# A change to a kernel

A Trainium2 kernel in raw Bass. Each change is traced through the code before it is run; then its result is given, and at the end why.

## The inputs

From the reference program:

~~~python
D_MODEL = 1024
BATCH = 1
SEQ = 256
DEPTH = 2
ATTN_HEAD_DIM = 64
ATTN_HEADS = D_MODEL // (2 * ATTN_HEAD_DIM)
ATTN_WIDTH = ATTN_HEADS * 2 * ATTN_HEAD_DIM
Q_BLOCK = 128
NUM_BUCKETS = 32
MAX_EXACT = NUM_BUCKETS // 2
MAX_DISTANCE = 128
SSD_D_INNER = 2 * D_MODEL
SSD_HEAD_DIM = 64
SSD_HEADS = SSD_D_INNER // SSD_HEAD_DIM
SSD_GROUPS = 4
SSD_D_STATE = 128
SSD_CONV = 4
SSD_CHUNK = 128
SSD_CONV_DIM = SSD_D_INNER + 2 * SSD_GROUPS * SSD_D_STATE
SSD_IN_DIM = 2 * SSD_D_INNER + 2 * SSD_GROUPS * SSD_D_STATE + SSD_HEADS
FFN_DIM = D_MODEL * 7 // 2
N_EXPERTS = 8
TOP_K = 2
NORM_EPS = 1e-6
kernel_name = "hybrid_diffattn_ssd_moe"
_drawn_inputs = setup_inputs
def setup_inputs(seed: int = 0) -> dict:
    key = jax.random.key(seed)
    ks = iter(jax.random.split(key, 40))
    n_even = (DEPTH + 1) // 2
    n_odd = DEPTH // 2
    def nrm(shape, scale):
        return jax.random.normal(next(ks), shape, jnp.float32) * scale
    def gain(shape):
        return 1.0 + nrm(shape, 0.02)
    dt0 = jnp.exp(jax.random.uniform(next(ks), (n_odd, SSD_HEADS), jnp.float32)
                  * (math.log(0.1) - math.log(0.001)) + math.log(0.001))
    dt_bias = dt0 + jnp.log(-jnp.expm1(-dt0))
    a_log = jnp.log(jax.random.uniform(next(ks), (n_odd, SSD_HEADS), jnp.float32, minval=1.0, maxval=16.0))
    return {
        "x": nrm((BATCH, SEQ, D_MODEL), 1.0),
        "rel_bias": nrm((NUM_BUCKETS, ATTN_HEADS), 0.5),
        "norm_mix": gain((DEPTH, D_MODEL)),
        "norm_ffn": gain((DEPTH, D_MODEL)),
        "attn_w_in": nrm((n_even, D_MODEL, 3 * ATTN_WIDTH), D_MODEL ** -0.5),
        "attn_q_gain": gain((n_even, ATTN_HEAD_DIM)),
        "attn_k_gain": gain((n_even, ATTN_HEAD_DIM)),
        "attn_lambda": nrm((n_even, 4, ATTN_HEAD_DIM), 0.1),
        "attn_subln": gain((n_even, 2 * ATTN_HEAD_DIM)),
        "attn_w_out": nrm((n_even, ATTN_WIDTH, D_MODEL), ATTN_WIDTH ** -0.5),
        "ffn_w_gate": nrm((n_even, D_MODEL, FFN_DIM), D_MODEL ** -0.5),
        "ffn_w_up": nrm((n_even, D_MODEL, FFN_DIM), D_MODEL ** -0.5),
        "ffn_w_down": nrm((n_even, FFN_DIM, D_MODEL), FFN_DIM ** -0.5),
        "ssd_w_in": nrm((n_odd, D_MODEL, SSD_IN_DIM), D_MODEL ** -0.5),
        "ssd_conv_w": nrm((n_odd, SSD_CONV, SSD_CONV_DIM), SSD_CONV ** -0.5),
        "ssd_conv_b": nrm((n_odd, SSD_CONV_DIM), 0.02),
        "ssd_dt_bias": dt_bias,
        "ssd_a_log": a_log,
        "ssd_d": gain((n_odd, SSD_HEADS)),
        "ssd_norm": gain((n_odd, SSD_D_INNER)),
        "ssd_w_out": nrm((n_odd, SSD_D_INNER, D_MODEL), SSD_D_INNER ** -0.5),
        "moe_router": nrm((n_odd, D_MODEL, N_EXPERTS), D_MODEL ** -0.5),
        "moe_w_gate": nrm((n_odd, N_EXPERTS, D_MODEL, FFN_DIM), D_MODEL ** -0.5),
        "moe_w_up": nrm((n_odd, N_EXPERTS, D_MODEL, FFN_DIM), D_MODEL ** -0.5),
        "moe_w_down": nrm((n_odd, N_EXPERTS, FFN_DIM, D_MODEL), FFN_DIM ** -0.5),
    }
def setup_inputs(seed=0):
    import zlib
    import numpy as np
    out = dict(_drawn_inputs(seed))
    spreads = {}
    factors = {}
    for name, (base, spread) in spreads.items():
        noise = np.random.default_rng([zlib.crc32(name.encode()), seed]).standard_normal(out[name].shape)
        drawn = base * np.exp(spread * noise) if base else spread * noise
        out[name] = __import__('jax').numpy.asarray(drawn.astype(out[name].dtype))
    for name, factor in factors.items():
        out[name] = (out[name] * factor).astype(out[name].dtype)
    return out
~~~

## The kernel

This version passes the check below. Parts that the changes do not touch are left out, as marked.

~~~python
import math
from contextlib import ExitStack
import numpy as np
import concourse.bass as bass
from concourse import mybir
F32 = mybir.dt.float32
F32R = mybir.dt.float32r
I32 = mybir.dt.int32
ALU = mybir.AluOpType
ACT = mybir.ActivationFunctionType
AX_X = mybir.AxisListType.X
P = 128
D = 1024
KD = D // P
T = 256
TT = T // P
HEADS = 8
HD = 64
F = 3584
NC_F = F // 512
DI = 2048
GROUPS = 4
NSTATE = 128
SH = 32
HPG = SH // GROUPS
E = 8
SLOTS = 96
PASSES = 3
JOBS = E * PASSES
LAMBDA_INIT = 0.8 - 0.6 * math.exp(0.0)
EPS = 1e-6
MASKED = -1e30
BUCKETS = 32
DENSE_RING = 3
RING = 7
SPLITS = 4
QUARTER = 1024
SLOT = 4096
CONSTS = {}
_at = 0
for _name, _n in (("ident", 128), ("anti", 128), ("mean_d", 128), ("mean_hd", 128), ("mean_v", 128),
                  ("mean_g", 128), ("upto", 128), ("before", 128), ("ones", 128), ("slot_no", SLOTS),
                  ("rank_of", E), ("eps", 1), ("one", 1), ("odd_even", 128), ("pair_of", 16), ("token", 2)):
    CONSTS[_name] = (_at, _at + _n)
    _at += _n
NCONST = _at
NORM_MIX, NORM_FFN, CONV_B, SSD_NORM, SUBLN, Q_GAIN, K_GAIN = 0, 16, 32, 56, 72, 73, 74
ROWS_B = 75
NDIST = 2 * P + P - 1
def constants():
    c = np.zeros((P, NCONST), np.float32)
    i = np.arange(P)
    def put(name, v):
        a, b = CONSTS[name]
        c[:, a:b] = v
    put("ident", np.eye(P))
    put("anti", np.eye(P)[::-1])
    put("mean_d", 1.0 / D)
    put("mean_hd", (i[:, None] // HD == i[None, :] // HD) / HD)
    put("mean_v", 1.0 / P)
    put("mean_g", 1.0 / (DI // GROUPS))
    put("upto", i[:, None] <= i[None, :])
    put("before", i[:, None] < i[None, :])
    put("ones", 1.0)
    put("slot_no", np.arange(SLOTS)[None, :])
    put("rank_of", (E - np.arange(E))[None, :])
    put("eps", EPS)
    put("one", 1.0)
    put("odd_even", i[:, None] % 2 == i[None, :] // HD)
    put("pair_of", i[:, None] // 2 == np.arange(16)[None, :])
    put("token", i[:, None] + P * np.arange(2)[None, :])
    dist = 255 - np.arange(NDIST)
    n = np.maximum(dist, 0)
    exact = BUCKETS // 2
    large = exact + (np.log(np.maximum(n, 1).astype(np.float32) / np.float32(exact)) / np.float32(math.log(128 / exact))
                     * np.float32(BUCKETS - exact)).astype(np.int32)
    bucket = np.where(n < exact, n, np.minimum(large, BUCKETS - 1))
    hot = np.zeros((BUCKETS + 1, NDIST), np.float32)
    for j in range(NDIST):
        hot[BUCKETS if dist[j] < 0 else bucket[j], j] = 1.0
    return c, hot
N_ROWS, N_MISC = 9, 3
def conv_block(i):
    return 16 + 2 * i if i < 4 else 2 * i - 8
class Chain:
    def __init__(self, eng, sem):
        self.eng, self.sem, self.n = eng, sem, 0
    def link(self, ins):
        self.n += 1
        ins.then_inc(self.sem, 1)
        self.eng.wait_ge(self.sem, self.n)
class Banks:
    def __init__(self, full, free, tile_end):
        self.full, self.free, self.tile_end = full, free, tile_end
        self.count, self.fulls = [0] * 8, [0] * 8
        self.at = {}
    def plan(self, name, bank, tile=None):
        self.at[name] = (bank, self.count[bank], self.fulls[bank], tile)
        self.count[bank] += 1
        self.fulls[bank] += tile is None
    def claim(self, pe, name):
        b, k = self.at[name][:2]
        if k:
            pe.wait_ge(self.free[b], k)
    def finish(self, ins, name):
        assert self.at[name][3] is None
        ins.then_inc(self.full[self.at[name][0]], 1)
    def ready(self, eng, name):
        b, _, k, tile = self.at[name]
        if tile:
            self.tile_end(eng, tile)
        else:
            eng.wait_ge(self.full[b], k + 1)
    def release(self, ins, name):
        ins.then_inc(self.free[self.at[name][0]], 1)
    def released(self, eng, name):
        b, k = self.at[name][:2]
        eng.wait_ge(self.free[b], k + 1)
ROWS_AT, MEAN_AT = 1, 3
RAW_SCALE_AT = {4 * t + 4: t for t in range(4)}
SQUARES_AT = {4 * t + 5: t for t in range(4)}
QK_MEAN_AT = {4 * t + 6: t for t in range(4)}
QK_SCALE_AT = {7: 0, 11: 1, 16: 2, 19: 3}
QK_MEAN_BANK = [6, 6, 0, 2]
SCORES_AT = {12: 0, 13: 1, 14: 2, 15: 3, 20: 4, 21: 5, 22: 6, 23: 7}
WEIGHTS_AT = {at + 1: h for at, h in SCORES_AT.items()}
TURN_AT = {at + 2: h for at, h in SCORES_AT.items()}
V_AT = {20: 0, 24: 1}
VALUES_AT = {21: 0, 22: 1, 25: 2, 26: 3}
O_MEAN_AT = {at + 1: b for at, b in VALUES_AT.items()}
O_SCALE_AT = {at + 2: b for at, b in VALUES_AT.items()}
VALUES_BANK = [1, 7, 4, 5]
O_MEAN_BANK = [0, 0, 6, 6]
def dense_tiles():
    tiles = []
    for t in range(2):
        tiles += [("attn_q", t), ("attn_k", t)]
    tiles += [("attn_v", 0), ("attn_v", 1), ("attn_out", 0), ("attn_out", 1)]
    for c in range(NC_F):
        tiles += [("ffn_gate", c), ("ffn_up", c)]
        if c:
            tiles.append(("ffn_down", c - 1))
    tiles.append(("ffn_down", NC_F - 1))
    tiles += [("ssd_b", 0), ("ssd_c", 0)] + [("ssd_x", t) for t in range(4)] + [("ssd_z", t) for t in range(4)]
    tiles += [("ssd_out", t) for t in range(4)]
    return tiles
def expert_tiles():
    tiles = []
    for c in range(NC_F):
        tiles += [("gate", c), ("up", c)]
        if c:
            tiles.append(("down", c - 1))
    tiles.append(("down", NC_F - 1))
    return tiles
def hybrid_trunk(nc, x, rel_bias, norm_mix, norm_ffn, attn_w_in, attn_q_gain, attn_k_gain, attn_lambda,
                 attn_subln, attn_w_out, ffn_w_gate, ffn_w_up, ffn_w_down, ssd_w_in, ssd_conv_w, ssd_conv_b,
                 ssd_dt_bias, ssd_a_log, ssd_d, ssd_norm, ssd_w_out, moe_router, moe_w_gate, moe_w_up,
                 moe_w_down, const, hot, out):
    DT = dense_tiles()
    DENSE = {name: n for n, name in enumerate(DT)}
    ND = len(DT)
    ET = expert_tiles()
    EXPERT = {name: m for m, name in enumerate(ET)}
    NE = len(ET)
    assert NE % RING == 0
    with ExitStack() as ctx:
        def sb(name, shape, dt=F32):
            return ctx.enter_context(nc.sbuf_tensor(name, shape, dt))
        def sem(name):
            return ctx.enter_context(nc.semaphore(name))
        cst = sb("cst", [P, NCONST])
        colA = sb("colA", [P, 96])
        colB = sb("colB", [P, 80])
        rows = sb("rows", [P, 2, P])
        dcol = sb("dcol", [P, 16])
        small = sb("small", [P, 64])
        rstd = sb("rstd", [P, T + TT])
        relb = sb("relb", [BUCKETS + 1, HEADS])
        flag = sb("flag", [P, 4], I32)
        tables = sb("tables", [P, 768])
        split_mem = sb("split_mem", [P, SPLITS * 2 * QUARTER + 3 * 2048], F32R)
        wsplit = split_mem[:, 0:SPLITS * 2 * QUARTER].rearrange("p (s a b) -> p s a b", s=SPLITS, a=2)
        def act_parts(at, *shape):
            names = " ".join("abcd"[:len(shape)])
            at += SPLITS * 2 * QUARTER
            return split_mem[:, at:at + int(np.prod(shape))].rearrange(
                f"p ({names}) -> p {names}", **{"abcd"[i]: n for i, n in enumerate(shape)})
        h2 = act_parts(0, 2, KD, T)
        in2 = [act_parts(at, 2, 4, T) for at in (4096, 0, 2048)]
        hTg = act_parts(2048, 2, KD, SLOTS)
        ehidT = act_parts(2048 + 1536, 2, 2, 4, SLOTS)
        HEAD = KD * T
        SLOT_AT = 3 * HEAD
        mem = sb("mem", [P, SLOT_AT + RING * SLOT])
        xT = mem[:, 0:HEAD].rearrange("p (k t) -> p k t", k=KD)
        sqT = mem[:, 4 * HEAD:5 * HEAD].rearrange("p (k t) -> p k t", k=KD)
        def slot_mem(s):
            return mem[:, SLOT_AT + s * SLOT:SLOT_AT + (s + 1) * SLOT]
        DENSE_SLOT = [4, 5, 6]
        EXPERT_SLOT = [3, 0, 1, 2, 4, 5, 6]
        def carve(spec, region, at, end):
            got = []
            for shape in spec:
                n = int(np.prod(shape))
                v = region[:, at:at + n]
                if len(shape) > 1:
                    names = " ".join("abc"[:len(shape)])
                    v = v.rearrange(f"p ({names}) -> p {names}", **{"abc"[i]: s for i, s in enumerate(shape)})
                got.append(v)
                at += n
            assert at <= end, (at, end)
            return got
        LAYER = (mem, HEAD, SLOT_AT + 3 * SLOT)
        qT, kT, V, oT, bias, A, L, lam_in, st, sqb, rq = carve(
            [(HEADS, T), (HEADS, T), (TT, D), (HEADS, T), (HEADS, T), (2, 384), (2, 2 * 384), (4 * HD,), (2, 16),
             (2, 512), (2, 512)], *LAYER)
        hid, sg = carve([(2, 4 * T), (4, 512)], *LAYER)
        hid = hid.rearrange("p b (f t) -> p b f t", f=4)
        (xsT, BT, CT, xd, xw, Bn, cbm, stS, dec, eC, cvb, wdt, dtv, dta, da, acs, w0, alog, rg) = carve(
            [(16, T), (4, T), (4, T), (2, 2 * 512), (2, 512), (2, P), (2, 2 * P), (2, 512), (4, 512), (2, 512),
             (2, 512), (KD, SH), (TT, SH), (TT, SH), (TT, SH), (TT, SH), (SH,), (2, SH), (2, T)], *LAYER)
        zr = slot_mem(3).rearrange("p (b t) -> p b t", b=16)
        xr = slot_mem(3)[:, 2048:4096].rearrange("p (b n) -> p b n", b=4)
        xin = slot_mem(3)[:, 0:TT * D].rearrange("p (a b) -> p a b", a=TT)
        AT = slot_mem(3)[:, 0:HEADS * 384].rearrange("p (h n) -> p h n", h=HEADS)
        onehot, ubias = tables[0:BUCKETS + 1, 0:NDIST], tables[0:HEADS, 384:384 + NDIST]
        scratch = nc.dram_tensor("bias_by_distance", (HEADS, 512), F32).ap()
        h_rows = nc.dram_tensor("h_rows", (T, D), F32).ap()
        xnat, hrow, ynat = carve([(TT, D), (D,), (D,)], mem, HEAD, SLOT_AT)
        gain_row = ynat
        ehid, esg, Pm = carve([(512,), (2, 512), (TT, SLOTS)], mem, 0, HEAD)
        lg, oh, tw, rj, cj, router, lower, beats = carve(
            [(TT, E), (4, TT * E), (12, TT * E), (TT, JOBS + 1), (TT, JOBS + 2), (KD, E), (E, E), (TT * E, 2, E)],
            tables, 0, 768)
        next_token, this_token = flag[0:SLOTS, 2:3], flag[0:SLOTS, 3:4]
        next_weight, this_weight = small[0:SLOTS, 41:42], small[0:SLOTS, 42:43]
        next_rate, this_rate = small[0:SLOTS, 43:44], small[0:SLOTS, 44:45]
        squared = small[:, 46:48]
        dense_in_slot = [sum(1 for n in range(1, ND) if DENSE_SLOT[n % DENSE_RING] == s) for s in range(RING)]
        def weights_landed(eng, n, q):
            slot = DENSE_SLOT[n % DENSE_RING]
            if n == 0:
                eng.wait_ge(in_first[q], 16)
            elif q == 0:
                eng.wait_ge(landed[slot], 16 * (n // DENSE_RING + (0 if slot == DENSE_SLOT[0] else 1)))
        def expert_landed(eng, tile, job):
            m = EXPERT[tile]
            s = EXPERT_SLOT[m % RING]
            eng.wait_ge(landed[s], job * (16 * NE // RING) + 16 * (dense_in_slot[s] + m // RING + 1))
            return view(tile[0], s)
        def quarter(w, q):
            n = w.shape[1] // 4
            return w[:, n * q:n * (q + 1), :]
        def C(name, n=P):
            a, b = CONSTS[name]
            return cst[0:n, a:b]
        bank = [ctx.enter_context(nc.psum_tensor(f"bank{b}", [P, 512], F32)) for b in range(8)]
        full = [sem(f"full{b}") for b in range(8)]
        free = [sem(f"free{b}") for b in range(8)]
        w_hi, w_lo = sem("w_hi"), sem("w_lo")
        w_used = sem("w_used")
        def dense_tile_end(eng, tile):
            eng.wait_ge(w_used, 4 * DENSE[tile] + 4)
        B = Banks(full, free, dense_tile_end)
        DENSE_NORM = {("attn_out", 1): 1, ("ffn_down", NC_F - 1): 2}
        CONV_TILES = [("ssd_b", 0), ("ssd_c", 0)] + [("ssd_x", t) for t in range(4)]
        CORE_AT = {("ssd_x", 3): 0, ("ssd_z", 0): 1, ("ssd_z", 1): 2, ("ssd_z", 2): 3}
        B.plan("mix", 2)
        for i in range(4):
            B.plan(("x", i), 4 + i)
        B.plan("rowsB", 4), B.plan("rowsA", 5), B.plan("dcol", 6), B.plan("ubias", 7)
        B.plan(("ms", 0), 6)
        for at in range(28):
            if at in QK_MEAN_AT:
                for hf in range(2):
                    B.plan(("qk_ms", 2 * QK_MEAN_AT[at] + hf), QK_MEAN_BANK[QK_MEAN_AT[at]] + hf)
            if at in SCORES_AT:
                for m in range(2):
                    B.plan(("s", SCORES_AT[at], m), 4 + m)
            if at in TURN_AT:
                B.plan(("at", TURN_AT[at]), 6)
            if at in VALUES_AT:
                B.plan(("o", VALUES_AT[at]), VALUES_BANK[VALUES_AT[at]])
            if at in O_MEAN_AT:
                B.plan(("o_ms", O_MEAN_AT[at]), O_MEAN_BANK[O_MEAN_AT[at]])
            if at % 4 == 0 and at < 24:
                t = at // 4
                for hf in range(2):
                    if t < 4:
                        B.plan(("qk", 2 * t + hf), 2 * (t % 2) + hf, ("attn_k" if t % 2 else "attn_q", t // 2))
                    else:
                        B.plan(("v", 2 * t - 8 + hf), 2 * (t % 2) + hf, ("attn_v", t - 4))
        for b in range(4):
            B.plan(("attn_acc", b), b, ("attn_out", 1) if b == 3 else None)
        B.plan(("ms", 1), 0)
        for c in range(NC_F):
            for hf in range(2):
                B.plan(("g", c, hf), 4 + hf, ("ffn_gate", c)), B.plan(("u", c, hf), 6 + hf, ("ffn_up", c))
        for b in range(4):
            B.plan(("ffn_acc", b), b, ("ffn_down", NC_F - 1) if b == 3 else None)
        B.plan(("ms", 2), 0), B.plan("dt", 1), B.plan("acs", 2)
        for i in range(10):
            B.plan(("conv", i), 4 + i % 4, CONV_TILES[i // 2])
        for g in range(GROUPS):
            B.plan(("xn", g, 0), 7), B.plan(("cb", g), 6), B.plan(("xn", g, 1), 4 if g else 1)
            if g:
                B.plan(("z", g - 1, 0), 0, ("ssd_z", g - 1)), B.plan(("z", g - 1, 1), 3, ("ssd_z", g - 1))
            else:
                B.plan(("conv", 10), 0, CONV_TILES[5]), B.plan(("conv", 11), 3, CONV_TILES[5])
            B.plan(("state", g), 1)
            for half in range(2):
                for c in range(TT):
                    B.plan(("ab", g, half, c), 4 + 2 * half + c)
            for half in range(2):
                B.plan(("y", g, half), 1 + half)
        B.plan(("z", 3, 0), 6, ("ssd_z", 3)), B.plan(("z", 3, 1), 7, ("ssd_z", 3))
        for g in range(GROUPS):
            B.plan(("y_ms", g), 4 + g)
        for b in range(4):
            B.plan(("ssd_acc", b), b, ("ssd_out", 3) if b == 3 else None)
        XNAT_BANK = {0: 5, 2: 6, 1: 7, 3: 0}
        B.plan("logits", 4)
        for i, b in XNAT_BANK.items():
            B.plan(("xnat", i), b)
        B.plan("rank", 2), B.plan("list0", 7)
        dense_uses = list(B.count)
        J = Banks(full, free, None)
        for c in range(NC_F):
            J.plan(("g", c), c % 2), J.plan(("hidT", c), 6)
        J.plan(("gather", 0), 1), J.plan(("gather", 1), 3)
        J.plan("list", 7)
        USES = list(J.count)
        BASE = list(dense_uses)
        FULL_BASE = list(B.fulls)
        for b in (1, 3):
            BASE[b] += 1
            FULL_BASE[b] += 1
        WQ = 4 * ND
        EXPERT_BUFFER = [(WQ + i) % SPLITS for i in range(SPLITS)]
        def tile_finished(eng, tile, job):
            eng.wait_ge(w_used, job * 4 * NE + (WQ + 4 * EXPERT[tile] + 4))
        def job_ready(eng, name, job):
            b = J.at[name][0]
            alone = [n for n, (bb, *_) in J.at.items() if bb == b and n[0] != "g"]
            eng.wait_ge(full[b], job * len(alone) + (FULL_BASE[b] + alone.index(name) + 1))
        def job_claim(eng, name, job):
            b, k = J.at[name][:2]
            eng.wait_ge(free[b], job * USES[b] + (BASE[b] + k))
        def job_released(eng, name, job):
            b, k = J.at[name][:2]
            eng.wait_ge(free[b], job * USES[b] + (BASE[b] + k + 1))
        def gather_ready(eng, half, job):
            b = 1 + 2 * half
            assert USES[3] == 1 and FULL_BASE[b]
            eng.wait_ge(full[b], job + FULL_BASE[b])
        landed = [sem(f"landed{s}") for s in range(RING)]
        h_hi, h_lo = sem("h_hi"), sem("h_lo")
        in_hi, in_lo = sem("in_hi"), sem("in_lo")
        in_x, in_const, in_rows, in_misc, in_lam = (sem(n) for n in ("in_x", "in_const", "in_rows", "in_misc", "in_lam"))
        in_bias, in_scratch, in_dt, in_router = sem("in_bias"), sem("in_scratch"), sem("in_dt"), sem("in_router")
        dve_step, act_step = sem("dve_step"), sem("act_step")
        ones_set = sem("ones_set")
        relb_set = sem("relb_set")
        sq_ready = sem("sq_ready")
        sum_ready = sem("sum_ready")
        in_ident, in_mix = sem("in_ident"), sem("in_mix")
        in_first = [sem(f"in_first{q}") for q in range(4)]
        qk_done = sem("qk_done")
        gate_silu_done, gate_scaled = sem("gate_silu_done"), sem("gate_scaled")
        wdt_ready = sem("wdt_ready")
        taps_done = sem("taps_done")
        router_ready, in_gain_row, rows_ready = sem("router_ready"), sem("in_gain_row"), sem("rows_ready")
        token_rate, rate_ready = sem("token_rate"), sem("rate_ready")
        rstd_ready = sem("rstd_ready")
        h_ready = sem("h_ready")
        qk_sq, qk_rstd = sem("qk_sq"), sem("qk_rstd")
        lam_dot, lam_exp, lam_ready = sem("lam_dot"), sem("lam_exp"), sem("lam_ready")
        logit_ready, p_ready, attn_ready = sem("logit_ready"), sem("p_ready"), sem("attn_ready")
        o_sq, o_rstd, o_ready, o_hi, o_lo = sem("o_sq"), sem("o_rstd"), sem("o_ready"), sem("o_hi"), sem("o_lo")
        sp_abs, sp_ln, a_exp, da_ready, w0_arg, w0_ready = (sem(n) for n in (
            "sp_abs", "sp_ln", "a_exp", "da_ready", "w0_arg", "w0_ready"))
        conv_first, conv_out = sem("conv_first"), sem("conv_out")
        xw_ready, arg1_ready, dec_ready, m_ready, ce_ready = (sem(n) for n in (
            "xw_ready", "arg1_ready", "dec_ready", "m_ready", "ce_ready"))
        cbm_ready = sem("cbm_ready")
        z_silu, gated, y_sq, y_sum, y_rstd, y_ready = (sem(n) for n in ("z_silu", "gated", "y_sq", "y_sum", "y_rstd", "y_ready"))
        top_diff, top_exp, sel_ready, flag_ready = (sem(n) for n in ("top_diff", "top_exp", "sel_ready", "flag_ready"))
        place_ready = sem("place_ready")
        list_ready, this_ready = sem("list_ready"), sem("this_ready")
        in_h_rows, in_hrow = sem("in_h_rows"), sem("in_hrow")
        summed = sem("summed")
        hg_hi = sem("hg_hi")
        hid_hi = sem("hid_hi")
# ... lines 394 to 396 left out
        def cols(w, c0):
            return w[:, c0:c0 + 512].rearrange("(k p) n -> p k n", p=P)
        def rws(w, t):
            return w[512 * t:512 * (t + 1), :].rearrange("(k p) n -> p k n", p=P)
        W_IN = ssd_w_in[0]
        SOURCE = {
# ... lines 403 to 410 left out
        def view(kind, s):
            by_rows = kind.endswith("out") or kind.endswith("down")
            return slot_mem(s).rearrange("p (k n) -> p k n", k=4 if by_rows else KD)
        def expert_source(kind, c, e):
            if kind == "down":
                w = moe_w_down.rearrange("o e (c k p) n -> (o e) c p k n", k=4, p=P)
                return w[bass.ds(e, 1), c].rearrange("a p k n -> (a p) k n")
            w = (moe_w_gate if kind == "gate" else moe_w_up).rearrange("o e (k p) n -> (o e) p k n", p=P)
            return w[bass.ds(e, 1), :, :, 512 * c:512 * (c + 1)].rearrange("a p k n -> (a p) k n")
        block = ctx.enter_context(nc.Block())
        def row_input(tile):
            kind, t = tile
            if kind == "ffn_down":
                return in2[0 if t < NC_F - 1 else 2], t
            return in2[t % 3], NC_F + t
        @block.sync
        def _(sp):
# ... lines 428 to 471 left out
            with sp.If(more > 0):
                with sp.Fori(1, PASSES) as p:
                    with sp.Fori(0, E) as e:
                        job_tiles(e, p * E + e, False)
# ... lines 476 to 526 left out
            def add_rows(job):
                pool.wait_ge(y_ready_e, 2 * (job + 2))
                if job:
                    pool.wait_ge(summed, 16 * (job + 1))
                pool.indirect_dma_start(out[0], bass.IndirectOffsetOnAxis(this_token, 0), ynat[0:SLOTS, :], None,
                                        compute_op=ALU.add).then_inc(summed, 16)
            def fetch_rows(job):
                pool.wait_ge(list_ready, job + 1)
                if job > 1:
                    pool.wait_ge(in_hrow, 16 * (job - 1))
                pool.indirect_dma_start(hrow[0:SLOTS, :], None, h_rows, bass.IndirectOffsetOnAxis(next_token, 0))\
                    .then_inc(in_hrow, 16)
            def jobs(first, end):
                for job in range(first, end):
                    if job:
                        add_rows(job - 1)
                    fetch_rows(job + 1)
# ... lines 544 to 556 left out
        def _(pe):
            def mm(o, lhsT, rhs, start, stop, shared=False):
                return nc.tensor.matmul(o, lhsT, rhs, start=start, stop=stop, skip_group_check=shared)
            def parts(tile, q, k):
                n = 4 * DENSE[tile] + q
                pe.wait_ge(w_lo, n + 1)
                wd = 1024 if tile[0].endswith("out") or tile[0].endswith("down") else 512
                return [wsplit[:, n % SPLITS, part, k * wd:(k + 1) * wd] for part in range(2)]
            def three(o, w, a, start, stop, shared=True):
                (w_h, w_l), (a_h, a_l) = w, a
                mm(o, w_h, a_h, start, False, shared)
                mm(o, w_h, a_l, False, False, shared)
                return mm(o, w_l, a_h, False, stop, shared)
# ... lines 570 to 584 left out
            def mean_of_sum(n):
                b = B.at["ms", n][0]
                B.claim(pe, ("ms", n))
                pe.wait_ge(in_const, 16)
                pe.wait_ge(sum_ready, n + 1)
                mm(bank[b][:, 0:T], C("mean_d"), sqT[:, 0, :], True, True)
                for tt in range(TT):
                    last = mm(bank[b][:, T + tt:T + tt + 1], sqT[:, 0, tt * P:(tt + 1) * P], C("mean_d")[:, 0:1],
                              True, True)
                B.finish(last, ("ms", n))
            def keep_busy(b, products, width=512, moving=cst):
                for _ in range(products):
                    mm(bank[b][:, 0:width], C("ident"), moving[:, 0:width], True, True)
# ... lines 598 to 726 left out
            def step_products():
                pe.wait_ge(wdt_ready, 1)
                B.claim(pe, "dt")
                for b in range(4):
                    B.released(pe, ("ffn_acc", b))
                for tt in range(TT):
                    for k in range(KD):
                        last = mm(bank[1][:, tt * P:(tt + 1) * P], xT[:, k, tt * P:(tt + 1) * P],
                                  wdt[:, k, :].unsqueeze(1).broadcast_to([P, P // SH, SH]), k == 0, k == KD - 1)
                B.finish(last, "dt")
            def decay_products():
                B.claim(pe, "acs")
                pe.wait_ge(da_ready, 1)
                for c in range(TT):
                    mm(bank[2][:, c * SH:(c + 1) * SH], C("upto"), da[:, c, :], True, True)
                B.finish(mm(bank[2][:, 64:64 + SH], C("ones"), da[:, 0, :], True, True), "acs")
# ... lines 743 to 811 left out
            def mean_of_next_group(g):
                def at(q):
                    if q == 0 and g < GROUPS - 1:
                        B.claim(pe, ("y_ms", g + 1))
                        pe.wait_ge(y_sum, g + 1)
                        B.finish(mm(bank[5 + g][:, 0:T], C("mean_g"), zr[:, 4 * g + 4, :], True, True), ("y_ms", g + 1))
                return at
# ... lines 819 to 857 left out
            def slot_list():
                for tt in range(TT):
                    last = mm(bank[7][0:SLOTS, 0:JOBS + 2], Pm[:, tt, :], cj[:, tt, :], tt == 0, tt == 1)
                return last
            def first_list():
                pe.wait_ge(table_ready, 1)
                B.claim(pe, "list0")
                B.finish(slot_list(), "list0")
            def turn_rows(job):
                pe.wait_ge(in_hrow, job * 16 + 16)
                for half in range(2):
                    b = 1 + 2 * half
                    for q in range(4):
                        d = 4 * half + q
                        last = nc.tensor.transpose(bank[b][:, q * SLOTS:(q + 1) * SLOTS],
                                                   hrow[0:SLOTS, d * P:(d + 1) * P], cst[0:SLOTS, 0:SLOTS])
                    last.then_inc(full[b], 1)
            def job_body(job, first=False):
# ... lines 876 to 888 left out
                def projected(kind, c, b, between=None):
                    if kind == "gate":
                        job_claim(pe, ("g", c), job)
                    split_products((kind, c), lambda q, j, part: hTg[:, part, 2 * q + j, :],
                                   lambda j: bank[b][0:SLOTS, :],
                                   lambda q, j: q == 0 and j == 0, lambda q, j: q == 3 and j == 1, between)
                def down_chunk(c, between=None):
                    if c == 0:
                        pe.wait_ge(y_ready_e, job * 2 + 2)
                    job_released(pe, ("hidT", c), job)
                    split_products(("down", c), lambda q, j, part: ehidT[:, c % 2, part, q, :],
                                   lambda j: bank[4 + j][0:SLOTS, :],
                                   lambda q, j: c == 0 and q == 0, lambda q, j: c == NC_F - 1 and q == 3, between)
                def turn_hidden(c):
                    job_claim(pe, ("hidT", c), job)
                    pe.wait_ge(hid_ready, job * NC_F + (c + 1))
                    for j in range(4):
                        last = nc.tensor.transpose(bank[6][:, j * SLOTS:(j + 1) * SLOTS], ehid[0:SLOTS, j * P:(j + 1) * P],
                                                   cst[0:SLOTS, 0:SLOTS])
                    last.then_inc(full[6], 1)
                def half_gathered(q):
                    if q % 2 == 0:
                        pe.wait_ge(free[1 + q], job * USES[1 + q] + BASE[1 + q])
                def list_inside(q):
                    if q == 0:
                        B.released(pe, "rank")
                    if q == 3:
                        first_list()
# ... lines 917 to 927 left out
                def finish_hidden(q):
                    if q == 2:
                        turn_hidden(NC_F - 1)
                    if q == 3:
                        job_claim(pe, ("gather", 0), job)
                        job_claim(pe, ("gather", 1), job)
                        turn_rows(job)
# ... lines 935 to 945 left out
        def _(act):
# ... lines 947 to 950 left out
            def logs_and_exps():
                nc.scalar.preload_act_table_set("natural_log_exp_and_others")
            logs_and_exps()
            SUMMED = ("x", "attn_acc", "ffn_acc", "ssd_acc")
            GAIN_AT = (NORM_MIX, NORM_FFN, NORM_MIX + KD, NORM_FFN + KD)
            def raw_hi(n, b):
                B.released(act, (SUMMED[n], b))
                for k in (2 * b, 2 * b + 1):
                    last = fn(h2[:, 0, k, :], xT[:, k, :], ACT.Identity, scale=colB[:, GAIN_AT[n] + k:GAIN_AT[n] + k + 1])
                last.then_inc(h_hi, 1)
            def squares(n):
                for b in range(4):
                    B.released(act, (SUMMED[n], b))
                    fn(sqT[:, 2 * b:2 * b + 2, :], xT[:, 2 * b:2 * b + 2, :], ACT.Square).then_inc(sq_ready, 1)
            def token_rms(n, width):
                b = B.at["ms", n][0]
                B.ready(act, ("ms", n))
                act.wait_ge(in_const, 16)
                B.release(fn(rstd[:, 0:width], bank[b][:, 0:width], ACT.Ln, bias=C("eps")), ("ms", n))
                B.released(act, ("ms", n))
                fn(rstd[:, 0:width], rstd[:, 0:width], ACT.Exp, scale=-0.5).then_inc(rstd_ready, 1)
# ... lines 972 to 982 left out
            def input_hi(tile, src):
                nc.scalar.copy(row_input(tile)[0][:, 0], src).then_inc(in_hi, 1)
            def qk_at(i):
                return (kT if i // 2 % 2 else qT)[:, 4 * (i // 4) + 2 * (i % 2):4 * (i // 4) + 2 * (i % 2) + 2, :]
            def copy_v(t):
                for tt in range(TT):
                    B.ready(act, ("v", 2 * t + tt))
                    act.wait_ge(rstd_ready, 1)
                    B.release(fn(V[:, tt, t * 512:(t + 1) * 512], bank[2 * t + tt][:, :], ACT.Identity,
                                 scale=rstd[:, T + tt:T + tt + 1]), ("v", 2 * t + tt))
# ... lines 993 to 1040 left out
            def silu_gate(c):
                for hf in range(2):
                    B.released(act, ("g", c, hf))
                    fn(sg[:, 2 * (c % 2) + hf, :], sg[:, 2 * (c % 2) + hf, :], ACT.Silu).then_inc(gate_silu_done, 1)
            def hidden_hi(c):
                for hf in range(2):
                    B.released(act, ("u", c, hf))
                if c:
                    dense_tile_end(act, ("ffn_down", c - 1))
                input_hi(("ffn_down", c), hid[:, c % 2, :, :])
            def conv_first_tap(t, halves):
                for i in halves:
                    B.released(act, ("conv", i))
                    if i >= 2:
                        act.wait_ge(conv_out, i - 1)
                    for j in range(2):
                        blk = conv_block(i) + j
                        last = fn(cvb[:, i % 2, j * T:(j + 1) * T], xr[:, i % 4, j * T:(j + 1) * T], ACT.Identity,
                                  bias=colB[:, CONV_B + blk:CONV_B + blk + 1], scale=colA[:, 72 + blk:73 + blk])
                    last.then_inc(conv_first, 1)
            def conv_silu(k):
                act.wait_ge(taps_done, k + 1)
                dest = BT if k < 2 else CT if k < 4 else xsT
                at = 2 * k - (0 if k < 2 else 4 if k < 4 else 8)
                fn(dest[:, at:at + 2, :], cvb[:, k % 2, :], ACT.Silu).then_inc(conv_out, 1)
            def ssd_decays():
                act.wait_ge(in_dt, 48)
                fn(alog[:, 0, :], alog[:, 0, :], ACT.Exp).then_inc(a_exp, 1)
                act.wait_ge(sp_abs, 1)
                chain.link(fn(dta[:, :, :], dta[:, :, :], ACT.Exp, scale=-1.0))
                fn(dta[:, :, :], dta[:, :, :], ACT.Ln, bias=C("one")).then_inc(sp_ln, 1)
# ... lines 1072 to 1087 left out
            def gate_silu(groups):
                for g in groups:
                    for hf in range(2):
                        B.released(act, ("z", g, hf))
                    fn(zr[:, 4 * g:4 * g + 4, :], zr[:, 4 * g:4 * g + 4, :], ACT.Silu).then_inc(z_silu, 1)
            def gated_squares(groups):
                for g in groups:
                    act.wait_ge(gated, g + 1)
                    fn(zr[:, 4 * g:4 * g + 4, :], xsT[:, 4 * g:4 * g + 4, :], ACT.Square).then_inc(y_sq, 1)
            def y_rms(g):
                B.ready(act, ("y_ms", g))
                if g >= 2:
                    act.wait_ge(y_ready, g - 1)
                B.release(fn(rg[:, g % 2, :], bank[4 + g][:, 0:T], ACT.Ln, bias=C("eps")), ("y_ms", g))
                B.released(act, ("y_ms", g))
                fn(rg[:, g % 2, :], rg[:, g % 2, :], ACT.Exp, scale=-0.5).then_inc(y_rstd, 1)
            def y_hi(g):
                act.wait_ge(y_ready, g + 1)
                if g in (1, 2):
                    dense_tile_end(act, ("ssd_z", 3))
                if g == 3:
                    dense_tile_end(act, ("ssd_out", 0))
                input_hi(("ssd_out", g), xsT[:, 4 * g:4 * g + 4, :])
            def constant_columns():
                for name, dest, src in (("rowsB", colB[:, 16:ROWS_B], bank[4][:, 16:ROWS_B]),
                                        ("rowsA", colA[:, :], bank[5][:, 0:96]),
                                        ("dcol", dcol[:, :], bank[6][:, 0:16]),
                                        ("ubias", ubias[:, :], bank[7][0:HEADS, 0:NDIST])):
                    B.ready(act, name)
                    B.release(nc.scalar.copy(dest, src), name)
# ... lines 1118 to 1248 left out
            def gathered_first():
                for half in range(2):
                    gather_ready(act, half, 0)
                    for q in range(4):
                        d = 4 * half + q
                        last = fn(hTg[:, 0, d, :], bank[1 + 2 * half][:, q * SLOTS:(q + 1) * SLOTS], ACT.Identity,
                                  scale=colB[:, NORM_FFN + KD + d:NORM_FFN + KD + d + 1])
                    last.then_inc(hg_hi, 1)
            def second_weight():
                act.wait_ge(top_diff, 1)
                fn(tw[:, 1, 0:TT], tw[:, 0, 0:TT], ACT.Exp).then_inc(top_exp, 1)
                nc.scalar.preload_act_table(ACT.Silu)
            def gathered(job):
                for half in range(2):
                    gather_ready(act, half, job)
                    nc.scalar.copy(hTg[:, 0, 4 * half:4 * half + 4, :], bank[1 + 2 * half][:, 0:4 * SLOTS])\
                        .then_inc(hg_hi, 1)
            def copy_result(job, halves=(0, 1)):
                act.wait_ge(w_used, job * 4 * NE + WQ)
                act.wait_ge(this_ready, job + 1)
                act.wait_ge(rows_ready, 4)
                for half in halves:
                    fn(ynat[0:SLOTS, half * 512:(half + 1) * 512], bank[4 + half][0:SLOTS, :], ACT.Identity,
                       scale=this_weight).then_inc(y_ready_e, 1)
            def job_body(job, first=False):
# ... lines 1274 to 1286 left out
                def silu_gate(c):
                    tile_finished(act, ("gate", c), job)
                    if c == 0:
                        act.wait_ge(rate_ready, job + 1)
                    fn(esg[0:SLOTS, c % 2, :], bank[c % 2][0:SLOTS, :], ACT.Silu, scale=this_rate)\
                        .then_inc(free[c % 2], 1)
                def hidden_hi(c):
                    job_ready(act, ("hidT", c), job)
                    nc.scalar.copy(ehidT[:, c % 2, 0, :, :], bank[6][:, 0:4 * SLOTS]).then_inc(hid_hi, 1)
                for tile in ET:
                    kind, c = tile
# ... lines 1298 to 1321 left out
        def _(dve):
            chain = Chain(dve, dve_step)
            link = chain.link
            V_ = nc.vector
            tt_, ts_, stt = V_.tensor_tensor, V_.tensor_scalar, V_.scalar_tensor_tensor
            V_.memset(sqT.rearrange("p k t -> p (k t)")[:, 0:512], 1.0).then_inc(ones_set, 1)
            def take_x(i):
                B.ready(dve, ("x", i))
                B.release(V_.tensor_copy(xT[:, 2 * i:2 * i + 2, :], bank[4 + i][:, :]), ("x", i))
            def bias_and_skip_tables():
                dve.wait_ge(in_const, 16)
                dve.wait_ge(in_misc, 16 * N_MISC)
                V_.memset(relb[BUCKETS:BUCKETS + 1, :], MASKED).then_inc(relb_set, 1)
                ts_(small[0:SH, 0:16], C("pair_of", SH), small[0:SH, 16:17], None, ALU.mult).then_inc(relb_set, 1)
            def lam_products():
                dve.wait_ge(in_lam, 16)
                for j in range(2):
                    V_.tensor_tensor_reduce(lam_in[:, 2 * j * HD:(2 * j + 1) * HD], lam_in[:, 2 * j * HD:(2 * j + 1) * HD],
                                            lam_in[:, (2 * j + 1) * HD:(2 * j + 2) * HD], 1.0, 0.0, ALU.mult, ALU.add,
                                            small[:, 20 + j:21 + j]).then_inc(lam_dot, 1)
                B.released(dve, "rowsB")
                link(ts_(small[:, 25:26], colB[:, Q_GAIN:Q_GAIN + 1], HD ** -0.5, None, ALU.mult))
                link(ts_(small[:, 26:27], colB[:, SUBLN:SUBLN + 1], 1.0 - LAMBDA_INIT, None, ALU.mult))
            def per_token(out, src):
                return tt_(out, src, rstd[:, 0:T].unsqueeze(1).broadcast_to([P, 2, T]), ALU.mult)
            def two(v):
                return v.rearrange("p (a t) -> p a t", a=2)
            def turned(v):
                return v.rearrange("p a (b t) -> p a b t", b=TT)[:, :, :, ::-1]
            def residual(acc, b):
                B.ready(dve, (acc, b))
                B.release(tt_(xT[:, 2 * b:2 * b + 2, :], xT[:, 2 * b:2 * b + 2, :],
                              bank[b][:, :].rearrange("p (a t) -> p a t", a=2), ALU.add), (acc, b))
            GAIN_AT = (NORM_MIX, NORM_FFN, NORM_MIX + KD)
            LAST_READER = (None, ("attn_out", 1), ("ffn_down", NC_F - 1))
            def raw_lo(n, b):
                dve.wait_ge(h_hi, 4 * n + b + 1)
                if n:
                    dense_tile_end(dve, LAST_READER[n])
                for k in (2 * b, 2 * b + 1):
                    last = stt(out=h2[:, 1, k, :], in0=xT[:, k, :], scalar=colB[:, GAIN_AT[n] + k:GAIN_AT[n] + k + 1],
                               in1=h2[:, 0, k, :].bitcast(F32), op0=ALU.mult, op1=ALU.subtract)
                last.then_inc(h_lo, 1)
            def sum_squares(n):
                dve.wait_ge(sq_ready, 4 * n + 4)
                for half in (4, 2, 1):
                    last = tt_(sqT[:, 0:half, :], sqT[:, 0:half, :], sqT[:, half:2 * half, :], ALU.add)
                    if half > 1:
                        link(last)
                last.then_inc(sum_ready, 1)
# ... lines 1372 to 1382 left out
            def input_lo(tile, src):
                place, i = row_input(tile)
                dve.wait_ge(in_hi, i + 1)
                tt_(place[:, 1], src, place[:, 0].bitcast(F32), ALU.subtract).then_inc(in_lo, 1)
            def lam():
                dve.wait_ge(lam_exp, 1)
                link(tt_(small[:, 24:25], small[:, 23:24], small[:, 22:23], ALU.subtract))
                ts_(small[:, 24:25], small[:, 24:25], -LAMBDA_INIT, None, ALU.add).then_inc(lam_ready, 1)
# ... lines 1391 to 1411 left out
            def scale_values(b):
                pair = slice(2 * b, 2 * b + 2)
                dve.wait_ge(o_rstd, b + 1)
                B.ready(dve, ("o", b))
                B.release(stt(out=oT[:, pair, :], in0=bank[VALUES_BANK[b]][:, :].rearrange("p (a t) -> p a t", a=2),
                              scalar=small[:, 26:27], in1=qT[:, pair, :], op0=ALU.mult, op1=ALU.mult), ("o", b))
                B.released(dve, ("o", b))
                V_.tensor_copy(small[:, 31:32], small[:, 24:25]).then_inc(o_ready, 1)
# ... lines 1420 to 1468 left out
            def gate_scale(c):
                dve.wait_ge(rstd_ready, 2)
                for hf in range(2):
                    B.ready(dve, ("g", c, hf))
                    B.release(per_token(two(sg[:, 2 * (c % 2) + hf, :]), two(bank[4 + hf][:, :])), ("g", c, hf))
            def hidden(c):
                for hf in range(2):
                    dve.wait_ge(gate_scaled, 2 * c + hf + 1)
                    B.ready(dve, ("u", c, hf))
                    if c >= 2:
                        dve.wait_ge(in_lo, c - 1)
                    B.release(tt_(hid[:, c % 2, 2 * hf:2 * hf + 2, :],
                                  sg[:, 2 * (c % 2) + hf, :].rearrange("p (a t) -> p a t", a=2),
                                  bank[6 + hf][:, :].rearrange("p (a t) -> p a t", a=2), ALU.mult), ("u", c, hf))
            def hidden_lo(c):
                input_lo(("ffn_down", c), hid[:, c % 2, :, :])
# ... lines 1485 to 1495 left out
            def decays():
                dve.wait_ge(sp_ln, 1)
                link(stt(out=dtv[:, :, :], in0=dtv[:, :, :], scalar=0.0, in1=dta[:, :, :], op0=ALU.max, op1=ALU.add))
                dve.wait_ge(a_exp, 1)
                stt(out=da[:, :, :], in0=dtv[:, :, :], scalar=-1.0,
                    in1=alog[:, 0, :].unsqueeze(1).broadcast_to([P, TT, SH]), op0=ALU.mult,
                    op1=ALU.mult).then_inc(da_ready, 1)
            def decay_sums():
                B.ready(dve, "acs")
                link(V_.tensor_copy(acs[:, :, :], bank[2][:, 0:TT * SH].rearrange("p (c h) -> p c h", c=TT)))
                link(tt_(w0, bank[2][:, 64:64 + SH], acs[:, 0, :], ALU.subtract))
                B.release(V_.tensor_copy(small[:, 30:31], small[:, 24:25]), "acs")
                V_.tensor_copy(small[:, 31:32], small[:, 24:25]).then_inc(w0_arg, 1)
            def conv_scale(i):
                dve.wait_ge(rstd_ready, 3)
                B.ready(dve, ("conv", i))
                if i >= 4:
                    dve.wait_ge(taps_done, i - 3)
                B.release(per_token(two(xr[:, i % 4, :]), two(bank[B.at["conv", i][0]][:, :])), ("conv", i))
# ... lines 1515 to 1565 left out
            def skip(g):
                for half in range(2):
                    B.ready(dve, ("y", g, half))
                    for j in range(2):
                        blk = 4 * g + 2 * half + j
                        last = stt(out=xsT[:, blk, :], in0=xsT[:, blk, :], scalar=dcol[:, blk:blk + 1],
                                   in1=bank[1 + half][:, j * T:(j + 1) * T], op0=ALU.mult, op1=ALU.add)
                    B.release(last, ("y", g, half))
            def scale_z(g):
                for hf in range(2):
                    B.ready(dve, ("z", g, hf))
                    at = 4 * g + 2 * hf
                    B.release(per_token(zr[:, at:at + 2, :], two(bank[B.at["z", g, hf][0]][:, :])), ("z", g, hf))
            def gate(groups):
                for g in groups:
                    dve.wait_ge(z_silu, g + 1)
                    for half in range(2):
                        B.released(dve, ("y", g, half))
                    tt_(xsT[:, 4 * g:4 * g + 4, :], xsT[:, 4 * g:4 * g + 4, :], zr[:, 4 * g:4 * g + 4, :],
                        ALU.mult).then_inc(gated, 1)
            def sum_gated(groups):
                for g in groups:
                    dve.wait_ge(y_sq, g + 1)
                    link(tt_(zr[:, 4 * g:4 * g + 2, :], zr[:, 4 * g:4 * g + 2, :], zr[:, 4 * g + 2:4 * g + 4, :], ALU.add))
                    tt_(zr[:, 4 * g, :], zr[:, 4 * g, :], zr[:, 4 * g + 1, :], ALU.add).then_inc(y_sum, 1)
            def ssd_norm(g):
                dve.wait_ge(y_rstd, g + 1)
                for b in range(4):
                    blk = 4 * g + b
                    last = stt(out=xsT[:, blk, :], in0=xsT[:, blk, :],
                               scalar=colB[:, SSD_NORM + blk:SSD_NORM + blk + 1], in1=rg[:, g % 2, :],
                               op0=ALU.mult, op1=ALU.mult)
                last.then_inc(y_ready, 1)
            def y_lo(g):
                input_lo(("ssd_out", g), xsT[:, 4 * g:4 * g + 4, :])
            SPLIT_LAST = (3, 4, 5, 6)
# ... lines 1602 to 1736 left out
            def first_lo(q):
                w = expert_landed(dve, ET[0], 0)
                dve.wait_ge(w_hi, WQ + q + 1)
                hi, lo = (wsplit[:, EXPERT_BUFFER[q], part, :].rearrange("p (k n) -> p k n", n=w.shape[2])
                          for part in range(2))
                tt_(lo, quarter(w, q), hi.bitcast(F32), ALU.subtract).then_inc(w_lo, 1)
# ... lines 1743 to 1745 left out
            def per_expert(v):
                return v.rearrange("p (t e) -> p t e", e=E)
# ... lines 1748 to 1786 left out
            def places(job):
                for tt in range(TT):
                    last = ts_(Pm[:, tt, :], C("slot_no"), rj[:, tt, bass.ds(job, 1)], None, ALU.is_equal)
                last.then_inc(place_ready, 1)
            def pass_places():
                link(V_.tensor_reduce(tw[:, 0, E:E + 1], bank[2][:, 2 * E:3 * E], AX_X, ALU.max))
                B.release(ts_(flag[:, 0:1], tw[:, 0, E:E + 1], float(SLOTS), None, ALU.is_gt), "rank")
                B.released(dve, "rank")
                V_.tensor_copy(flag[:, 1:2], flag[:, 0:1]).then_inc(flag_ready, 1)
# ... lines 1796 to 1798 left out
            def rated_difference():
                dve.wait_ge(token_rate, 1)
                tt_(tw[:, 0, 0:TT], tw[:, 0, 0:TT], rate, ALU.mult).then_inc(top_diff, 1)
            def later_places():
                for p in range(1, PASSES):
                    later = rj[:, :, p * E:(p + 1) * E]
                    link(ts_(under, place, float(p * SLOTS), float(T), ALU.is_lt, ALU.mult))
                    link(stt(out=later, in0=place, scalar=-float(p * SLOTS), in1=under, op0=ALU.add, op1=ALU.add))
                V_.memset(rj[:, :, JOBS:JOBS + 1], -1.0)
            def two_weights():
                dve.wait_ge(top_exp, 1)
                link(ts_(den, tw[:, 1, 0:TT], 1.0, None, ALU.add))
                link(V_.reciprocal(w1, den))
                link(tt_(w1, w1, rate, ALU.mult))
                link(tt_(w2, w1, tw[:, 1, 0:TT], ALU.mult))
            def combined_weights():
# ... lines 1815 to 1817 left out
                V_.tensor_copy(cj[:, :, 1:1 + E], comb)
                for p in range(1, PASSES):
                    link(ts_(under, place, float(p * SLOTS), None, ALU.is_ge))
                    link(tt_(cj[:, :, 1 + p * E:1 + (p + 1) * E], comb, under, ALU.mult))
# ... lines 1822 to 1834 left out
            def first_list():
                B.ready(dve, "list0")
                V_.tensor_copy(this_rate, bank[7][0:SLOTS, JOBS + 1:JOBS + 2]).then_inc(rate_ready, 1)
                V_.tensor_copy(next_token, bank[7][0:SLOTS, 0:1])
                B.release(V_.tensor_copy(next_weight, bank[7][0:SLOTS, 1:2]), "list0")
                B.released(dve, "list0")
                V_.tensor_copy(small[:, 31:32], small[:, 24:25]).then_inc(list_ready, 1)
            def take_rate(job):
                dve.wait_ge(list_ready, job + 1)
                V_.tensor_copy(this_rate, next_rate).then_inc(rate_ready, 1)
            def gathered(job):
                for half in range(2):
                    gather_ready(dve, half, job)
                    dve.wait_ge(hg_hi, job * 2 + (half + 1))
                    b = 1 + 2 * half
                    o = hTg[:, :, 4 * half:4 * half + 4, :]
                    tt_(o[:, 1], bank[b][:, 0:4 * SLOTS].rearrange("p (k n) -> p k n", k=4), o[:, 0].bitcast(F32),
                        ALU.subtract).then_inc(free[b], 1)
            def take_list(job):
                dve.wait_ge(summed, job * 16 + 16)
                dve.wait_ge(list_ready, job + 1)
                V_.tensor_copy(this_token, next_token)
                V_.tensor_copy(this_weight, next_weight).then_inc(this_ready, 1)
            def next_list(job):
                job_ready(dve, "list", job)
                dve.wait_ge(this_ready, job + 2)
                dve.wait_ge(rate_ready, job + 1)
                V_.tensor_copy(next_rate, bank[7][0:SLOTS, JOBS + 1:JOBS + 2])
                V_.tensor_copy(next_token, bank[7][0:SLOTS, 0:1])
                V_.tensor_copy(next_weight, bank[7][0:SLOTS, bass.ds(job + 2, 1)]).then_inc(free[7], 1)
                job_released(dve, "list", job)
                V_.tensor_copy(small[:, 31:32], small[:, 24:25]).then_inc(list_ready, 1)
            def job_body(job, first=False):
# ... lines 1868 to 1883 left out
                def hidden(c):
                    job_released(dve, ("g", c), job)
                    tile_finished(dve, ("up", c), job)
                    if c:
                        job_ready(dve, ("hidT", c - 1), job)
                    tt_(ehid[0:SLOTS, :], esg[0:SLOTS, c % 2, :], bank[2 + c % 2][0:SLOTS, :], ALU.mult)\
                        .then_inc(hid_ready, 1)
                def hidden_lo(c):
                    dve.wait_ge(hid_hi, job * NC_F + (c + 1))
                    tt_(ehidT[:, c % 2, 1, :, :], bank[6][:, 0:4 * SLOTS].rearrange("p (k n) -> p k n", k=4),
                        ehidT[:, c % 2, 0, :, :].bitcast(F32), ALU.subtract).then_inc(free[6], 1)
                def rows_times_gain(i):
                    dve.wait_ge(in_gain_row, 16)
                    dve.wait_ge(summed, 16)
                    at = (slice(None), i // 2, slice((i % 2) * 512, (i % 2 + 1) * 512))
                    tt_(xnat[at], xnat[at], gain_row[:, (i % 2) * 512:(i % 2 + 1) * 512], ALU.mult)\
                        .then_inc(rows_ready, 1)
                ROWS_BEHIND = {("up", 2): 0, ("down", 1): 1, ("gate", 3): 2, ("up", 3): 3}
# ... lines 1902 to 1941 left out
INPUTS = ["x", "rel_bias", "norm_mix", "norm_ffn", "attn_w_in", "attn_q_gain", "attn_k_gain", "attn_lambda",
# ... lines 1943 to 1945 left out
def kernel(**inputs):
# ... lines 1947 to 1952 left out
    args = [nc.dram_tensor(name, a.shape, mybir.dt.from_np(a.dtype), kind="ExternalInput").ap()
            for name, a in arrays.items()]
    args.append(nc.dram_tensor("out", (1, T, D), F32, kind="ExternalOutput").ap())
# ... lines 1956 to 1959 left out
~~~

## The check

Each version is built for the chip and then run in the instruction-level simulator with its race detector on. The run must end, and the outputs must be finite and agree with the reference within bounds. A version can fail by a data race, a semaphore race, a deadlock, NaN or inf, wrong values, a read of memory that it has not written, or a refusal by the build. The simulator fills memory that was never written with NaN and refuses most reads of bytes that still belong to an earlier tile.

## Change 1, to the kernel above

~~~diff
--- before.py
+++ after.py
@@ -24,8 +24,8 @@
 SH = 32
 HPG = SH // GROUPS
 E = 8
-SLOTS = 96
-PASSES = 3
+SLOTS = 128
+PASSES = 2
 JOBS = E * PASSES
 LAMBDA_INIT = 0.8 - 0.6 * math.exp(0.0)
 EPS = 1e-6
@@ -188,7 +188,7 @@
         h2 = act_parts(0, 2, KD, T)
         in2 = [act_parts(at, 2, 4, T) for at in (4096, 0, 2048)]
         hTg = act_parts(2048, 2, KD, SLOTS)
-        ehidT = act_parts(2048 + 1536, 2, 2, 4, SLOTS)
+        ehidT = act_parts(4096, 2, 2, 4, SLOTS)
         HEAD = KD * T
         SLOT_AT = 3 * HEAD
         mem = sb("mem", [P, SLOT_AT + RING * SLOT])
~~~

### Trace

1. Hunks, in order.
   - Hunk 1: `SLOTS` goes 96 → 128 and `PASSES` 3 → 2, so `JOBS` goes 24 → 16. This touches `slot_no`/`NCONST`, `hTg`, `ehidT`, `Pm`, `rj`, `cj`, every `[0:SLOTS]` operand, the transposes in banks 1, 3 and 6, bank 7 columns `0:JOBS + 2`, and the `PASSES` loops.
   - Hunk 2: the `ehidT` offset goes 3584 → 4096.

2. Do the split regions fit? `hTg` has 2·8·128 = 2048 elements, at 2048..4096. `ehidT` has 2·2·4·128 = 2048, at 4096..6144. The region after `wsplit` is `3 * 2048` = 6144. The two views abut without overlap.

3. Who held the newly covered bytes?
   - `hTg` now reaches 3584..4096. The previous holder is the low half of `in2[2]` (3072..4096) for `("ssd_out", 2)`. The old `hTg` low half (2816..3584) already overlapped that operand, so the same order of tile reads is needed.
   - `ehidT` now reaches 5120..6144, the low half of `in2[0]`, last filled for `("ssd_out", 3)`. Its first writer is `hidden_hi(1)`, at 5120..5632. That write waits through `job_ready(act, ("hidT", c), job)` for `last.then_inc(full[6], 1)` on a PE transpose issued after the ssd_out products. The Trainium skill (TensorE page) says matmuls complete in program order, so those reads are over. `hidden_lo` waits for `hid_hi`, which follows that.

4. Do the other carvings fit?
   - `ehid, esg, Pm`: 512 + 1024 + 256 = 1792, against `HEAD` = 2048. `Pm` grows from 1536..1728 to 1536..1792, still inside block k=6 of `xT`, which it already shared.
   - `tables`: 16+64+192+34+36+64+64+256 = 726 ≤ 768. `router` moves from 374..438 to 342..406. Both ranges straddle `onehot` (ends 383) and `ubias` (starts 384), so its load has the same earlier users to wait for.

5. Total SBUF in bytes per partition. `NCONST` = 9·128+128+8+1+1+128+16+2 = 1436, or 5744 B. `mem` is 34816·4 = 139264 and `split_mem` 57344. The rest: 384+320+1024+64+256+1032+32+16+3072 = 6200. The sum is 208552 B, against 224 − 16 = about 208 KiB. Growth is 128 B and about 4,300 B remain.

6. PSUM and operand shapes. `bank[6][:, j * SLOTS:(j + 1) * SLOTS]` for j=0,1,2,3 ends at 128, 256, 384 and 512, exactly one bank of fp32. Banks 1 and 3 in `turn_rows` end at 512 also. `cst[0:SLOTS, 0:SLOTS]` is the whole 128×128 identity, since `ident` is first in `CONSTS`. Outputs `bank[b][0:SLOTS, :]` use 128 partitions, legal for PE, ACT and DVE. Reads of `bank[1 + 2 * half][:, 0:4 * SLOTS]` cover just what the four transposes wrote.

7. Are partitions 96..127 written before use? `hrow[0:SLOTS, :]` is filled by the indirect DMA and `turn_rows` waits `in_hrow`. `next_token`, `next_weight` and `this_rate` come from `bank[7][0:SLOTS, ...]`, written by `slot_list` with a `Pm` slice 128 wide. `places` writes all 128 columns from `slot_no`. `ynat[0:SLOTS]` waits `rows_ready` 4, which covers the gain row in all 128 partitions.

8. Capacity and indices. Two passes hold 2·128 = 256 = `T` tokens per expert, the maximum. For p=1, place 0 gives 0−128+256 = 128 and place 127 gives 255, neither matching slots 0..127. Place 128 gives 0 and place 255 gives 127. Selected tokens are therefore covered once. The unselected place formula is left out; if it were T plus a rank, p=1 would give at least 128, no match. The flag compares against `float(SLOTS)`, the new first-pass capacity.

9. List columns. `cj` has 18: token 0, weights 1..8 and 9..16, rate 17. `next_list(0)` reads column 2, `next_list(7)` column 9, `next_list(15)` column 17, inside the 18. `rj` column 16 is −1, so the list past the end is empty. Repeated indices in one scatter-add are a hardware hazard by the Trainium skill's DMA page.

10. Semaphores. `sp.Fori(1, PASSES)` makes one trip, with jobs `p * E + e` = 8..15. Counts such as `job * 4 * NE + WQ` or `job * USES[b] + BASE[b]` are per job and contain no slot count. `USES`, `B.plan` and ring positions are unchanged. Bodies of `job_body`, `gather_first` and the later loops are left out, so any literal 96 or 24 there cannot be excluded.

11. No fault follows from the printed lines. The riskiest new access is the upper half of `ehidT` over the low half of `in2[0]`, closed by `job_ready(act, ("hidT", c), job)`; next is the exactly full bank at 4·128. The forecast is a pass, with residual doubt in unseen lines that depend on the slot width.

Verdict before the run: it passes the check (chance of passing: 87 in 100).

### Result

The version passed the check. It also gave the right result on a Trainium2 chip.

## Why change 1 passed

A near version failed with a data race:

~~~text
RaceCondition: Single-core race (core 0)
READ(split_mem) without proper synchronization with prior op WRITE(split_mem) which is Activation instruction #451, but this READ is only synchronized with Activation instructions through #449.
Prior Instruction I-9276 : ACT TensorCopy wait:S[full6]>=26 out=[dt.float32r@split_mem_set+11776:[[14336, 128], [1, 512]]] in=[dt.float32@bank6_set:[[512, 128], [1, 512]]]  update:S[hid_hi]++1
[cut]
~~~

From that version to this one:

~~~diff
--- before.py
+++ after.py
@@ -189,5 +189,5 @@
         in2 = [act_parts(at, 2, 4, T) for at in (4096, 0, 2048)]
         hTg = act_parts(2048, 2, KD, SLOTS)
-        ehidT = act_parts(2048 + 1536, 2, 2, 4, SLOTS)
+        ehidT = act_parts(4096, 2, 2, 4, SLOTS)
         HEAD = KD * T
         SLOT_AT = 3 * HEAD
~~~

`SLOTS = 128` enlarges both views. `hTg` becomes 2·8·128 = 2048 elements at 2048..4096, so it would cover the old `ehidT` start, 2048 + 1536 = 3584. The rule comes from the code: two `act_parts` views must not share bytes that are still needed. `ehidT = act_parts(4096, 2, 2, 4, SLOTS)` makes them abut and ends at 6144, the end of the region.

In the near version, `ehidT` stayed at 3584. Its even-chunk high part, 4·128 = 512 elements, occupied 3584..4096, which is `hTg[:, 1, 4:8, :]`, the low parts of the last four blocks. The message names exactly this write: `split_mem_set+11776` is 8192 + 3584, 512 wide, fed from bank 6 and updating `hid_hi`, hence `hidden_hi`. The READ is not printed; it is likely a PE product taking `hTg[:, part, 2 * q + j, :]` for a gate or up tile. For the gathered rows the printed `half_gathered` makes PE wait on `free[1]` and `free[3]`, and no printed line makes the up products that PE issues between `turn_hidden(c)` and its next wait on `free[6]` wait for that chunk's `hid_hi`. Waiting would not save the values, since `hTg` is needed until the last up tile of the job. With 96 slots, `hTg` ended at 3584 and the same line was disjoint.

The trace in hindsight. The forecast was right. Step 2 decided it: `hTg` at 2048..4096 and `ehidT` at 4096..6144 "abut without overlap". It did not work out the collision at 3584 that hunk 2 avoids. Step 3 left the new `hTg` bytes at "the same order of tile reads is needed", without a closing line. Step 8 rested on a guess about the unselected place formula, and step 10 on left-out bodies. The simulator pass settles those for the simulated inputs.

To carry over. When a shared size constant grows, recompute start and end of every hand-placed view that uses it, including offsets written as literals such as `2048 + 1536`, and check that views live at the same time stay disjoint in the bytes still needed.
